# A change to a kernel

A Trainium2 kernel in Tile. Each change is traced through the code before it is run; then its result is given, and at the end why.

## The inputs

From the reference program:

~~~python
D_MODEL = 1024
BATCH = 1
SEQ = 512
DEPTH = 1
RET_HEADS = 4
RET_HEAD_DIM = 128
ATT_HEADS = 4
ATT_HEAD_DIM = 128
IDX_HEADS = 8
IDX_DIM = 64
RET_WIDTH = RET_HEADS * RET_HEAD_DIM
ATT_WIDTH = ATT_HEADS * ATT_HEAD_DIM
MIX_WIDTH = RET_WIDTH + ATT_WIDTH
FFN_HIDDEN = -(-(8 * D_MODEL) // (3 * 256)) * 256
TOPK_MAX = 256
ROPE_THETA = 10000.0
RET_CHUNK = 128
IDX_BLOCK = 128
ATT_BLOCK = 32
LN_EPS = 1e-5
DEEPNORM_ALPHA = (2.0 * DEPTH) ** 0.25
DEEPNORM_BETA = (8.0 * DEPTH) ** -0.25
IN_SIZES = (RET_WIDTH, RET_WIDTH, RET_WIDTH, RET_WIDTH,
            ATT_WIDTH, ATT_WIDTH, ATT_WIDTH,
            IDX_HEADS * IDX_DIM, IDX_DIM, IDX_HEADS)
IN_COLS = sum(IN_SIZES)
IN_SPLITS = tuple(int(s) for s in np.cumsum(IN_SIZES)[:-1])
kernel_name = "hybrid_retention_dsa_deepnorm"
_drawn_inputs = setup_inputs
def setup_inputs(seed: int = 0) -> dict:
    key = jax.random.key(seed)
    ks = jax.random.split(key, 12)
    f32 = jnp.float32
    x = jax.random.normal(ks[0], (BATCH, SEQ, D_MODEL), f32)
    start = jax.random.randint(ks[1], (BATCH, 1), 0, 4096, dtype=jnp.int32)
    positions = (start + jnp.arange(SEQ, dtype=jnp.int32)[None, :]).astype(jnp.int32)
    w_in = jax.random.normal(ks[2], (DEPTH, D_MODEL, IN_COLS), f32) * D_MODEL ** -0.5
    ret_gn_gain = 1.0 + 0.02 * jax.random.normal(ks[3], (DEPTH, RET_WIDTH), f32)
    w_out = jax.random.normal(ks[4], (DEPTH, MIX_WIDTH, D_MODEL), f32) * (MIX_WIDTH ** -0.5 * DEEPNORM_BETA)
    ln_mix_gain = 1.0 + 0.02 * jax.random.normal(ks[5], (DEPTH, D_MODEL), f32)
    ln_mix_bias = 0.02 * jax.random.normal(ks[6], (DEPTH, D_MODEL), f32)
    w_gate_up = jax.random.normal(ks[7], (DEPTH, D_MODEL, 2 * FFN_HIDDEN), f32) * D_MODEL ** -0.5
    w_down = jax.random.normal(ks[8], (DEPTH, FFN_HIDDEN, D_MODEL), f32) * (FFN_HIDDEN ** -0.5 * DEEPNORM_BETA)
    ln_ffn_gain = 1.0 + 0.02 * jax.random.normal(ks[9], (DEPTH, D_MODEL), f32)
    ln_ffn_bias = 0.02 * jax.random.normal(ks[10], (DEPTH, D_MODEL), f32)
    return {"x": x, "positions": positions, "w_in": w_in, "ret_gn_gain": ret_gn_gain,
            "w_out": w_out, "ln_mix_gain": ln_mix_gain, "ln_mix_bias": ln_mix_bias,
            "w_gate_up": w_gate_up, "w_down": w_down,
            "ln_ffn_gain": ln_ffn_gain, "ln_ffn_bias": ln_ffn_bias}
def setup_inputs(seed=0):
    import zlib
    import numpy as np
    out = dict(_drawn_inputs(seed))
    spreads = {}
    factors = {}
    for name, (base, spread) in spreads.items():
        noise = np.random.default_rng([zlib.crc32(name.encode()), seed]).standard_normal(out[name].shape)
        drawn = base * np.exp(spread * noise) if base else spread * noise
        out[name] = __import__('jax').numpy.asarray(drawn.astype(out[name].dtype))
    for name, factor in factors.items():
        out[name] = (out[name] * factor).astype(out[name].dtype)
    return out
~~~

## The kernel

This version passes the check below.

~~~python
import math
from contextlib import ExitStack
import numpy as np
import concourse.bass as bass
import concourse.tile as tile
from concourse import mybir
from concourse._compat import with_exitstack
F32 = mybir.dt.float32
F32R = mybir.dt.float32r
I32 = mybir.dt.int32
AF = mybir.ActivationFunctionType
ALU = mybir.AluOpType
P = 128
S = 512
D = 1024
KT = D // P
NB = S // P
FH = 2816
NF = FH // P
HEADS = 4
IH = 8
TOPK = 128
EPS = 1e-5
ALPHA = 2.0 ** 0.25
ATT_SCALE = 128.0 ** -0.5
IDX_SCALE = (64.0 ** -0.5) * float(np.float32(8.0 ** -0.5))
MASKED = -3.0e38
TAKEN = -3.4e38
TAKEN_EDGE = -3.35e38
NEG = -1.0e30
MAGIC = 12582912.0
TWO_PI = 2.0 * math.pi
MANUAL = False
BIG = TWO_PI * 4096.0
def _parts(value, cuts):
    out, rest = [], value
    for c in cuts:
        q = math.floor(rest / 2.0 ** c) * 2.0 ** c
        out.append(q)
        rest -= q
    return out, rest
BIG_PARTS, BIG_REST = _parts(BIG, (8, 1, -6, -13, -20))
PI_PARTS, PI_REST = _parts(TWO_PI, (-9, -21))
BIG_TAIL = BIG - BIG_PARTS[0] - BIG_PARTS[1] - BIG_PARTS[2]
@with_exitstack
def hybrid_layer_kernel(ctx: ExitStack, tc: tile.TileContext, xT, x, pos, w0, wf, wt, wo,
                        wgu, wd, gng, lmg, lmb, lfg, lfb, ident_d, cols_d, masks_d, decay_d, out):
    nc = tc.nc
    V, A, G, T = nc.vector, nc.scalar, nc.gpsimd, nc.tensor
    const = ctx.enter_context(tc.tile_pool(name="const", bufs=1))
    big = ctx.enter_context(tc.tile_pool(name="big", bufs=1))
    wp = ctx.enter_context(tc.tile_pool(name="wp", bufs=3))
    tp = ctx.enter_context(tc.tile_pool(name="tp", bufs=14))
    sp = ctx.enter_context(tc.tile_pool(name="sp", bufs=6))
    if MANUAL:
        ctx.enter_context(tc.manual_schedule())
    psp = ctx.enter_context(tc.tile_pool(name="psp", bufs=4, space=bass.MemoryType.PSUM))
    def psd(name):
        return psp.tile([P, 512], F32, tag="d", name=name)
    def psu(name):
        return psp.tile([P, 512], F32, tag="u", name=name)
    def tmp(name, dt=F32):
        return tp.tile([P, 512], dt, tag="t", name=name)
    def unit(tag, name, dt=F32):
        return big.tile([P, 4, S], dt, tag=tag, name=name)
    def dma(dst, src):
        nc.sync.dma_start(dst, src)
    def row(v, n):
        return bass.AP(tensor=v.tensor, offset=v.offset, ap=[[0, P], [1, n]])
    def split(eng_lo, hi, lo, src):
        A.copy(hi, src)
        eng_lo.tensor_tensor(lo, src, hi.bitcast(F32), op=ALU.subtract)
    def mm3(acc, lh, ll, rh, rl, first, last):
        T.matmul(acc, lhsT=lh, rhs=rh, start=first, stop=False)
        T.matmul(acc, lhsT=lh, rhs=rl, start=False, stop=False)
        T.matmul(acc, lhsT=ll, rhs=rh, start=False, stop=last)
    xh2 = [unit(f"X{i}", f"xh{i}", F32R) for i in range(2)]
    xl2 = [unit(f"X{2 + i}", f"xl{i}", F32R) for i in range(2)]
    xh = [xh2[kt // 4][:, kt % 4] for kt in range(KT)]
    xl = [xl2[kt // 4][:, kt % 4] for kt in range(KT)]
    cols = const.tile([P, 4], F32, name="cols")
    pos_i = tp.tile([P, S], I32, tag="t", name="pos_i")
    w0r, xr = [], []
    for kt in range(KT):
        r = wp.tile([P, 640], F32, tag="raw", name=f"w0r{kt}")
        q = tmp(f"xr{kt}")
        nc.scalar.dma_start(q, xT[kt]) if kt == 0 else dma(q, xT[kt])
        dma(r, w0[kt])
        w0r.append(r)
        xr.append(q)
        if kt == 1:
            dma(cols, cols_d)
            dma(pos_i, row(pos, S))
    ident = const.tile([P, P], F32, name="ident")
    masks = const.tile([P, 2, P], F32, name="masks")
    dma(ident, ident_d)
    dma(masks, masks_d)
    tables = unit("s7", "tables")
    CT, ST, CI, SI = (tables[:, i] for i in range(4))
    def rotary_tables():
        ang = tmp("ang")
        rr = tmp("rr")
        hh = tmp("hh")
        kk = tmp("kk")
        V.tensor_copy(rr, pos_i)
        V.tensor_scalar(ang, rr, cols[:, 0:1], None, op0=ALU.mult)
        V.tensor_scalar(hh, ang, 1.0 / BIG, MAGIC, op0=ALU.mult, op1=ALU.add)
        V.tensor_scalar(hh, hh, MAGIC, None, op0=ALU.subtract)
        def sub_mul(dst, mult, const_, src):
            V.scalar_tensor_tensor(dst, in0=mult, scalar=-const_, in1=src, op0=ALU.mult, op1=ALU.add)
        for c in BIG_PARTS[:3]:
            sub_mul(ang, hh, c, ang)
        sub_mul(rr, hh, BIG_TAIL, ang)
        V.tensor_scalar(kk, rr, 1.0 / TWO_PI, MAGIC, op0=ALU.mult, op1=ALU.add)
        V.tensor_scalar(kk, kk, MAGIC, None, op0=ALU.subtract)
        sub_mul(ang, kk, PI_PARTS[0], ang)
        sub_mul(ang, hh, BIG_PARTS[3], ang)
        sub_mul(ang, hh, BIG_PARTS[4], ang)
        sub_mul(ang, kk, PI_PARTS[1], ang)
        sub_mul(ang, hh, BIG_REST, ang)
        sub_mul(ang, kk, PI_REST, ang)
        V.tensor_scalar(kk, ang, 1.0 / TWO_PI, MAGIC, op0=ALU.mult, op1=ALU.add)
        V.tensor_scalar(kk, kk, MAGIC, None, op0=ALU.subtract)
        sub_mul(ang, kk, TWO_PI, ang)
        A.activation(ST, ang, AF.Sin, scale=cols[:, 1:2])
        A.activation(rr, ang, AF.Abs)
        A.activation(CT, rr, AF.Sin, scale=-1.0, bias=cols[:, 2:3])
        for q in range(4):
            nc.scalar.dma_start(CI[32 * q:32 * q + 32], CT[0:64:2])
            nc.scalar.dma_start(SI[32 * q:32 * q + 32], ST[64 * (q // 2):64 * (q // 2) + 64:2])
    acc0 = [psd(f"acc0_{i}") for i in range(4)] + [psu("acc0_4")]
    for kt in range(KT):
        wh = wp.tile([P, 640], F32R, tag="wh", name=f"w0h{kt}")
        wl = wp.tile([P, 640], F32R, tag="wl", name=f"w0l{kt}")
        if kt == 0:
            V.tensor_copy(wh, w0r[kt])
            A.copy(xh[kt], xr[kt])
            V.tensor_tensor(wl, w0r[kt], wh.bitcast(F32), op=ALU.subtract)
            G.tensor_tensor(xl[kt], xr[kt], xh[kt].bitcast(F32), op=ALU.subtract)
        else:
            split(V if kt % 2 else G, xh[kt], xl[kt], xr[kt])
            split(V, wh, wl, w0r[kt])
        if kt == 1:
            rotary_tables()
        for p, (a, b) in enumerate(((wh, xh), (wl, xh), (wh, xl))):
            for i in range(5):
                o = 0 if i == 0 else P
                T.matmul(acc0[i][:, o:], lhsT=a[:, i * P:i * P + P], rhs=b[kt][:, o:],
                         start=(kt == 0 and p == 0), stop=(kt == KT - 1 and p == 2))
    def rope(dst, src, ct, st, lo=0):
        t1 = tmp("rt1")
        t2 = tmp("rt2")
        n = slice(lo, S)
        V.tensor_tensor(t1[:, n], src[:, n], ct[:, n], op=ALU.mult)
        V.tensor_tensor(t2[0:64, n], src[64:128, n], st[64:128, n], op=ALU.mult)
        V.tensor_tensor(t2[64:128, n], src[0:64, n], st[0:64, n], op=ALU.mult)
        if dst is not None:
            G.tensor_tensor(dst, t1[:, n], t2[:, n], op=ALU.add)
        return t1, t2
    M = S - P
    qa = big.tile([P, 4, M], F32R, tag="s4", name="qa")
    qb = big.tile([P, 4, M], F32R, tag="s5", name="qb")
    ql = big.tile([P, 4, M], F32R, tag="s6", name="ql")
    kk3 = big.tile([P, 3, S], F32R, tag="s8", name="kk3")
    kh, kl = kk3[:, 0], (kk3[:, 1], kk3[:, 2])
    iwr = tmp("iwr")
    iw = const.tile([P, NB, IH], F32, name="iw")
    def index_rope():
        G.memset(kk3[:, 1:].bitcast(F32), 0.0)
        A.activation(iwr, acc0[0], AF.Copy, scale=IDX_SCALE)
        t1, t2 = rope(None, acc0[0], CI, SI)
        ks = tmp("ks")
        G.tensor_tensor(ks, t1, t2, op=ALU.add)
        for b in (0, 64):
            for i in range(2):
                d = slice(b + 32 * i, b + 32 * i + 32)
                s = slice(b, b + 32)
                A.copy(kh[d], ks[s])
            V.tensor_tensor(kl[0][s], ks[s], kh[s].bitcast(F32), op=ALU.subtract)
            V.tensor_tensor(kl[1][d], ks[s], kh[s].bitcast(F32), op=ALU.subtract)
        yield
        for i in range(4):
            qs = tmp("qs")
            rope(qs[:, P:], acc0[1 + i], CI, SI, P)
            A.copy(qa[:, i], qs[:, P:])
            A.copy(qb[:, i], qs[:, P:])
            G.tensor_tensor(ql[:, i], qs[:, P:], qa[:, i].bitcast(F32), op=ALU.subtract)
            yield
        nc.gpsimd.dma_start(qa[32:64].bitcast(F32), ql[0:32].bitcast(F32))
        nc.gpsimd.dma_start(qa[96:128].bitcast(F32), ql[64:96].bitcast(F32))
        nc.gpsimd.dma_start(qb[0:32].bitcast(F32), ql[32:64].bitcast(F32))
        nc.gpsimd.dma_start(qb[64:96].bitcast(F32), ql[96:128].bitcast(F32))
        iwp = psu("iwp")
        for j in range(1, NB):
            T.transpose(iwp[:, j * P:(j + 1) * P], iwr[:, j * P:(j + 1) * P], ident)
        A.copy(iw[:, 1:], iwp.rearrange("p (j c) -> p j c", c=P)[:, 1:, 32:32 + IH])
        yield
    stream = []
    for c in range(8):
        stream.append((wf[c], "GG"))
        if c == 7:
            stream += [(wt[1, i], "GG") for i in range(2)]
    stream += [(wt[g, i], "GG") for g in (2, 0) for i in range(2)]
    for pair in range(2):
        stream += [(wo[c], "VG") for c in range(4)]
    stream += [(wgu[f], "VV") for f in range(NF)]
    stream += [(wd[c], "VV") for c in range(NF // 2)]
    ready, taken, raws = [], [0], {}
    def prepare():
        k = len(ready)
        if k >= 2 * len(stream):
            return
        src, engs = stream[k // 2]
        if k % 2 == 0:
            raws[0] = wp.tile([P, 2, 1024], F32, tag="raw", name=f"raw{k // 2}")
            dma(raws[0], src)
        h = wp.tile([P, 1024], F32R, tag="wh", name=f"wh{k}")
        l = wp.tile([P, 1024], F32R, tag="wl", name=f"wl{k}")
        split(V if engs[k % 2] == "V" else G, h, l, raws[0][:, k % 2])
        ready.append((h, l))
    def weight(ahead=2):
        k = taken[0]
        taken[0] += 1
        while len(ready) < min(k + 1 + ahead, 2 * len(stream)):
            prepare()
        return ready[k]
    akT = unit("s0", "akT")
    aqT = unit("s1", "aqT")
    rkT = unit("s2", "rkT")
    rqT = unit("s3", "rqT")
    feats = [akT, aqT, rkT, rqT]
    gnb = const.tile([P, S], F32, name="gnb")
    dma(gnb, row(gng, S))
    def proj_feature(c):
        for i in range(2):
            h, l = weight()
            acc = psd(f"pf{c}_{i}")
            for kt in range(KT):
                cs = slice(kt * P, kt * P + P)
                mm3(acc, h[:, cs], l[:, cs], xh[kt], xl[kt], kt == 0, kt == KT - 1)
            rope(feats[c // 2][:, 2 * (c % 2) + i], acc, CT, ST)
            yield
    tok = {}
    def proj_token(g):
        tok[g] = unit(("s4", "s5", "s6")[g], ("av", "rv", "grg")[g])
        accs = [psd(f"pt{g}_{b}") for b in range(NB)]
        for c in range(4):
            h, l = weight()
            for b in range(NB):
                bs = slice(b * P, b * P + P)
                for k in range(2):
                    kt = 2 * c + k
                    ks = slice(k * S, k * S + S)
                    mm3(accs[b], xh[kt][:, bs], xl[kt][:, bs], h[:, ks], l[:, ks], kt == 0, kt == KT - 1)
                if c == 3:
                    if g == 2:
                        sg = tmp("sg")
                        A.activation(sg, accs[b], AF.Silu)
                        G.tensor_tensor(tok[g][:, b], sg, gnb, op=ALU.mult)
                    else:
                        A.copy(tok[g][:, b], accs[b])
            yield
    score = unit("s9", "score")
    def logits(j):
        n = (j + 1) * P
        acc = score[:, j]
        qs = slice((j - 1) * P, j * P)
        for h in range(IH):
            lp = psu(f"lg{j}_{h}")
            q = (qa, qb)[h % 2][:, h // 2, qs]
            T.matmul(lp[:, :n], lhsT=q, rhs=kh[:, :n], start=True, stop=False)
            T.matmul(lp[:, :n], lhsT=q, rhs=kl[h % 2][:, :n], start=False, stop=True)
            rl = tmp("rl")
            A.activation(rl[:, :n], lp[:, :n], AF.Relu)
            wcol = iw[:, j, h:h + 1]
            if h == 0:
                V.tensor_scalar(acc[:, :n], rl[:, :n], wcol, 0.0, op0=ALU.mult, op1=ALU.add)
            else:
                V.scalar_tensor_tensor(acc[:, :n], in0=rl[:, :n], scalar=wcol, in1=acc[:, :n], op0=ALU.mult, op1=ALU.add)
        d = slice(j * P, n)
        V.tensor_tensor(acc[:, d], acc[:, d], masks[:, 0], op=ALU.add)
    def topk(j):
        n = (j + 1) * P
        a = score[:, j, :n]
        for it in range(TOPK // 8):
            m8 = sp.tile([P, 8], F32, tag="m8", name="m8")
            V.max(m8, a)
            V.match_replace(out=a, in_to_replace=m8, in_values=a, imm_value=TAKEN)
            yield
        V.tensor_scalar(a, a, TAKEN_EDGE, NEG, op0=ALU.is_gt, op1=ALU.mult)
        yield
    def chain(*its):
        for it in its:
            yield from it
    def interleave(main, *sides):
        credit = [0.0] * len(sides)
        for _ in main:
            for i, (it, ratio) in enumerate(sides):
                credit[i] += ratio
                while credit[i] >= 1.0 and next(it, "end") != "end":
                    credit[i] -= 1.0
    def drain(it):
        for _ in it:
            pass
    half = const.tile([P, 4], F32, name="half")
    G.memset(half, -0.5)
    def rstd_of(var, n):
        e = sp.tile([P, 4], F32, tag="ve", name="ve")
        r = sp.tile([P, 4], F32, tag="rs", name="rs")
        V.tensor_scalar(e[:, :n], var, EPS, None, op0=ALU.add)
        G.tensor_tensor(r[:, :n], e[:, :n], half[:, :n], op=ALU.pow)
        return r
    mixt = {}
    def put_mix(g, b, src):
        bs = slice(b * P, b * P + P)
        s3 = src.rearrange("p (k c) -> p k c", c=P)
        mh, ml = mixt[g]
        A.copy(mh[:, :, bs], s3)
        V.tensor_tensor(ml[:, :, bs], s3, mh[:, :, bs].bitcast(F32), op=ALU.subtract)
    rt = {}
    def ret_score(b, h):
        sc = psu(f"rs{b}_{h}")
        n = (b + 1) * P
        for d in range(b + 1):
            j = b - d
            T.matmul(sc[:, d * P:(d + 1) * P], lhsT=rkT[:, h, j * P:(j + 1) * P],
                     rhs=rqT[:, h, b * P:(b + 1) * P], start=True, stop=True)
        st = tmp("rst")
        V.tensor_tensor(st[:, :n], sc[:, :n], rt["decay"][:, h, :n], op=ALU.mult)
        rt[b, h] = st
    def ret_inner(b, h):
        if h == 0:
            rt[b] = psu(f"ri{b}")
        hs = slice(h * P, h * P + P)
        for d in range(b + 1):
            T.matmul(rt[b][:, hs], lhsT=rt[b, h][:, d * P:(d + 1) * P], rhs=tok[1][:, b - d, hs],
                     start=(d == 0), stop=(d == b))
    def ret_norm(b):
        st = sp.tile([P, 4, 6], F32, tag="st", name="st")
        mv = sp.tile([P, 4, 2], F32, tag="mv", name="mv")
        for h in range(HEADS):
            V.bn_stats(st[:, h], rt[b][:, h * P:(h + 1) * P])
        for h in range(HEADS):
            V.bn_aggr(mv[:, h], st[:, h])
        r = rstd_of(mv[:, :, 1], 4)
        z = tmp("rz")
        for h in range(HEADS):
            hs = slice(h * P, h * P + P)
            V.tensor_scalar(z[:, hs], rt[b][:, hs], mv[:, h, 0:1], r[:, h:h + 1], op0=ALU.subtract, op1=ALU.mult)
        rt[b] = z
    def ret_gate(b):
        zz = tmp("rzz")
        V.tensor_tensor(zz, rt[b], tok[2][:, b], op=ALU.mult)
        zp = psu(f"rz{b}")
        for h in range(HEADS):
            hs = slice(h * P, h * P + P)
            T.transpose(zp[:, hs], zz[:, hs], ident)
        put_mix(0, b, zp)
    def retention():
        units = [(b, h) for b in range(NB) for h in range(HEADS)]
        for i in range(len(units) + 1):
            if i < len(units):
                ret_score(*units[i])
            if i >= 1:
                ret_inner(*units[i - 1])
                if units[i - 1][1] == HEADS - 1:
                    ret_norm(units[i - 1][0])
            yield
    at = {}
    def att_score(b, h):
        n = (b + 1) * P
        sc = psu(f"as{b}_{h}")
        T.matmul(sc[:, :n], lhsT=aqT[:, h, b * P:n], rhs=akT[:, h, :n], start=True, stop=True)
        bias = masks[:, 1] if b == 0 else score[:, b, :n]
        st = tmp("ast")
        mx = sp.tile([P, 4], F32, tag="mx", name="mx")
        V.tensor_tensor_reduce(out=st[:, :n], in0=sc[:, :n], in1=bias, scale=1.0, scalar=-3.0e38,
                               op0=ALU.add, op1=ALU.max, accum_out=mx[:, 0:1])
        V.tensor_scalar(mx[:, 1:2], mx[:, 0:1], -ATT_SCALE, None, op0=ALU.mult)
        e = tmp("ae")
        A.activation(e[:, :n], st[:, :n], AF.Exp, scale=ATT_SCALE, bias=mx[:, 1:2], accum_out=mx[:, 2:3])
        V.reciprocal(mx[:, 3:4], mx[:, 2:3])
        p = tmp("ap")
        V.tensor_scalar(p[:, :n], e[:, :n], mx[:, 3:4], None, op0=ALU.mult)
        at[b, h] = p
    def att_tr(b, h):
        n = (b + 1) * P
        pt = psu(f"apt{b}_{h}")
        for j in range(b + 1):
            js = slice(j * P, j * P + P)
            T.transpose(pt[:, js], at[b, h][:, js], ident)
        pts = tmp("apts")
        A.copy(pts[:, :n], pt[:, :n])
        at[b, h] = pts
    def att_pv(b, h):
        if h == 0:
            at[b] = psu(f"ao{b}")
        hs = slice(h * P, h * P + P)
        for j in range(b + 1):
            T.matmul(at[b][:, hs], lhsT=tok[0][:, j, hs], rhs=at[b, h][:, j * P:(j + 1) * P],
                     start=(j == 0), stop=(j == b))
        if h == HEADS - 1:
            put_mix(1, b, at[b])
    def scores(b):
        for h in range(HEADS):
            att_score(b, h)
    def values(b):
        for i in range(HEADS + 1):
            if i < HEADS:
                att_tr(b, i)
            if i >= 1:
                att_pv(b, i - 1)
    ir = index_rope()
    next(ir)
    interleave(chain(*[proj_feature(c) for c in range(4)]), (ir, 1.0))
    drain(ir)
    for j in range(1, NB):
        logits(j)
    tk = chain(topk(1), topk(2), topk(3))
    interleave(chain(*[proj_feature(c) for c in range(4, 8)], proj_token(1)), (tk, 3.0))
    rt["decay"] = unit("s7", "decay")
    dma(rt["decay"], decay_d)
    mixt[0] = unit("s8", "mrh", F32R), unit("s10", "mrl", F32R)
    rets = retention()
    interleave(proj_token(2), (tk, 3.0), (rets, 2.0))
    interleave(proj_token(0), (tk, 3.0), (rets, 2.3))
    drain(tk)
    drain(rets)
    mixt[1] = unit("X0", "mah", F32R), unit("X1", "mal", F32R)
    x1p = [big.tile([P, 2, D], F32, tag=f"X{2 + i}", name=f"x1_{i}") for i in range(2)]
    x1 = [x1p[b // 2][:, b % 2] for b in range(NB)]
    gb = big.tile([P, 2, D], F32, tag="s2", name="gbm")
    for b in range(NB):
        dma(x1[b], x[b * P:(b + 1) * P])
    for i, v in enumerate((lmg, lmb)):
        dma(gb[:, i], row(v, D))
    def norm(y, halves, g, store=None):
        st = sp.tile([P, 2, 6], F32, tag="lst", name="lst")
        mv = sp.tile([P, 2], F32, tag="lmv", name="lmv")
        for i in range(2):
            cs = slice(i * S, i * S + S)
            V.scalar_tensor_tensor(y[:, cs], in0=y[:, cs], scalar=ALPHA, in1=halves[i], op0=ALU.mult, op1=ALU.add)
            V.bn_stats(st[:, i], y[:, cs])
        V.bn_aggr(mv, st)
        r = rstd_of(mv[:, 1:2], 1)
        for i in range(2):
            cs = slice(i * S, i * S + S)
            V.scalar_tensor_tensor(y[:, cs], in0=y[:, cs], scalar=mv[:, 0:1], in1=g[:, 0, cs], op0=ALU.subtract, op1=ALU.mult)
        for i in range(2):
            cs = slice(i * S, i * S + S)
            V.scalar_tensor_tensor(y[:, cs], in0=y[:, cs], scalar=r[:, 0:1], in1=g[:, 1, cs], op0=ALU.mult, op1=ALU.add)
            if store is not None:
                dma(store[:, cs], y[:, cs])
    yh = [unit(t, f"yh{i}", F32R) for i, t in enumerate(("s3", "s5"))]
    yl = [unit(t, f"yl{i}", F32R) for i, t in enumerate(("s6", "s7"))]
    def turn(b):
        bs = slice(b * P, b * P + P)
        for i in range(2):
            tr = psu(f"tr{b}_{i}")
            for k in range(4):
                T.transpose(tr[:, k * P:(k + 1) * P], x1[b][:, (4 * i + k) * P:(4 * i + k + 1) * P], ident)
            s3 = tr.rearrange("p (k c) -> p k c", c=P)
            A.copy(yh[i][:, :, bs], s3)
            V.tensor_tensor(yl[i][:, :, bs], s3, yh[i][:, :, bs].bitcast(F32), op=ALU.subtract)
    accm = {}
    def mix_part(pair, g):
        bl = (2 * pair, 2 * pair + 1)
        if g == 0:
            for b in bl:
                accm[b] = [psd(f"mx{b}_{i}") for i in range(2)]
        mh, ml = mixt[g]
        ws = []
        def go(k, b):
            bs = slice(b * P, b * P + P)
            while len(ws) <= k:
                ws.append(weight(0 if len(ws) == 3 else 1 if len(ws) == 2 else 2))
            h, l = ws[k]
            for i in range(2):
                cs = slice(i * S, i * S + S)
                mm3(accm[b][i], mh[:, k, bs], ml[:, k, bs], h[:, cs], l[:, cs], g == 0 and k == 0, g == 1 and k == 3)
        if g == 0:
            for k in range(4):
                for b in bl:
                    go(k, b)
                yield
        else:
            for k in range(2):
                for b in bl:
                    go(k, b)
            yield
            for b in bl:
                for k in range(2, 4):
                    go(k, b)
                norm(x1[b], accm[b], gb)
                yield
    scores(0)
    ret_gate(0)
    ret_gate(1)
    m = mix_part(0, 0)
    next(m)
    scores(1)
    next(m)
    values(0)
    ret_gate(2)
    next(m)
    scores(2)
    next(m)
    values(1)
    ret_gate(3)
    drain(m)
    m = mix_part(0, 1)
    next(m)
    values(2)
    next(m)
    scores(3)
    drain(m)
    m = mix_part(1, 0)
    next(m)
    turn(0)
    next(m)
    values(3)
    next(m)
    turn(1)
    drain(m)
    drain(mix_part(1, 1))
    gf = big.tile([P, 2, D], F32, tag="s9", name="gbf")
    for i, v in enumerate((lfg, lfb)):
        dma(gf[:, i], row(v, D))
    hu = [unit(t, f"hu{i}") for i, t in enumerate(("s0", "s1", "s4", "s8", "s10", "X0"))]
    def hT(f):
        return hu[f // 4][:, f % 4]
    def gate_up(f, parts):
        ws, accs = [], []
        for i in range(2):
            ws.append(weight(1))
            accs.append((psd if f % 2 else psu)(f"gu{f}_{i}"))
        for lo, hi in parts:
            ts = slice(lo, hi)
            for i in range(2):
                h, l = ws[i]
                for kt in range(KT):
                    cs = slice(kt * P, kt * P + P)
                    mm3(accs[i][:, ts], h[:, cs], l[:, cs], yh[kt // 4][:, kt % 4, ts], yl[kt // 4][:, kt % 4, ts],
                        kt == 0, kt == KT - 1)
            yield
        sg = tmp("fg")
        A.activation(sg, accs[0], AF.Silu)
        V.tensor_tensor(hT(f), sg, accs[1], op=ALU.mult)
    first = [gate_up(f, ((0, 256), (256, 512))) for f in range(1)]
    for g in first:
        next(g)
    turn(2)
    turn(3)
    for g in first:
        drain(g)
    for f in range(1, NF):
        drain(gate_up(f, ((0, S),)))
    accd = [[(psu, psd)[b % 2](f"dn{b}_{i}") for i in range(2)] for b in range(NB)]
    LATE = 3
    late = []
    for c in range(NF // 2):
        for i in range(2):
            f = 2 * c + i
            h, l = weight(2 if f < NF - LATE else 0)
            th = tmp("th", F32R)
            tl = tmp("tl", F32R)
            split(V, th, tl, hT(f))
            if f >= NF - LATE:
                late.append((f, h, l, th, tl))
                continue
            for b in range(NB):
                bs = slice(b * P, b * P + P)
                for n in range(2):
                    cs = slice(n * S, n * S + S)
                    mm3(accd[b][n], th[:, bs], tl[:, bs], h[:, cs], l[:, cs], f == 0, False)
    for b in range(NB):
        bs = slice(b * P, b * P + P)
        for n in range(2):
            cs = slice(n * S, n * S + S)
            for f, h, l, th, tl in late:
                mm3(accd[b][n], th[:, bs], tl[:, bs], h[:, cs], l[:, cs], False, f == NF - 1)
        norm(x1[b], accd[b], gf, out[b * P:(b + 1) * P])
def _constants():
    inv = (10000.0 ** (-np.arange(0, 128, 2) / 128.0)).astype(np.float32)
    cols = np.zeros((P, 4), np.float32)
    cols[:, 0] = np.concatenate([inv, inv])
    cols[:64, 1] = 1.0
    cols[64:, 1] = -1.0
    cols[:, 2] = np.float32(math.pi / 2)
    q = np.arange(P)[:, None]
    k = np.arange(P)[None, :]
    masks = np.zeros((P, 2, P), np.float32)
    masks[:, 0] = np.where(k <= q, 0.0, MASKED)
    masks[:, 1] = np.where(k <= q, 0.0, NEG)
    i = np.arange(S)[None, :]
    j = np.arange(P)[:, None]
    decay = np.zeros((P, HEADS, S), np.float32)
    for h in range(HEADS):
        g = 1.0 - 2.0 ** (-5.0 - h)
        decay[:, h] = np.where(i >= j, g ** np.maximum(i - j, 0) * 128.0 ** -0.5, 0.0)
    return np.eye(P, dtype=np.float32), cols, masks, decay
def _layout(x, positions, w_in, ret_gn_gain, w_out, ln_mix_gain, ln_mix_bias, w_gate_up, w_down,
            ln_ffn_gain, ln_ffn_bias):
    x2 = x[0]
    w = w_in[0]
    rq, rk, rv, rg, aq, ak, av = (w[:, 512 * i:512 * i + 512] for i in range(7))
    iq, ik, iw = w[:, 3584:4096], w[:, 4096:4160], w[:, 4160:4168]
    w0 = np.zeros((D, 640), w.dtype)
    w0[:, 0:32] = ik[:, :32]
    w0[:, 32:40] = iw
    w0[:, 64:96] = ik[:, 32:]
    w0[:, 128:] = iq.reshape(D, 4, 2, 2, 32).transpose(0, 1, 3, 2, 4).reshape(D, 512)
    wf = np.stack([ak, aq, rk, rq]).reshape(4, KT, P, 2, 2, P).transpose(0, 3, 2, 4, 1, 5).reshape(8, P, 2, KT * P)
    wt = np.stack([av, rv, rg]).reshape(3, 2, 4, P, 512).transpose(0, 1, 3, 2, 4)
    wo = w_out[0].reshape(4, 2, P, D).transpose(0, 2, 1, 3)
    wgu = w_gate_up[0].reshape(KT, P, 2, NF, P).transpose(3, 1, 2, 0, 4).reshape(NF, P, 2, KT * P)
    wd = w_down[0].reshape(NF // 2, 2, P, D).transpose(0, 2, 1, 3)
    return [("xT", x2.T.reshape(KT, P, S)), ("x", x2), ("pos", positions[0]), ("w0", w0.reshape(KT, P, 640)),
            ("wf", wf), ("wt", wt), ("wo", wo), ("wgu", wgu), ("wd", wd), ("gng", ret_gn_gain[0]),
            ("lmg", ln_mix_gain[0]), ("lmb", ln_mix_bias[0]), ("lfg", ln_ffn_gain[0]), ("lfb", ln_ffn_bias[0])]
def kernel(**inputs):
    import concourse.bacc as _bacc
    from concourse.bass_utils import run_bass_kernel_spmd as _run
    named = _layout(**{k: np.asarray(v) for k, v in inputs.items()})
    named += list(zip(("ident", "cols", "masks", "decay"), _constants()))
    nc = _bacc.Bacc("TRN2", target_bir_lowering=False, num_devices=1)
    arrays, args = {}, []
    for name, a in named:
        a = np.ascontiguousarray(a)
        arrays[f"in_{name}_dram"] = a
        args.append(nc.dram_tensor(f"in_{name}_dram", a.shape, mybir.dt.from_np(a.dtype), kind="ExternalInput").ap())
    args.append(nc.dram_tensor("out_0_dram", (S, D), F32, kind="ExternalOutput").ap())
    with tile.TileContext(nc) as tc:
        hybrid_layer_kernel(tc, *args)
    r = _run(nc, [arrays], core_ids=[0])
    return r.results[0]["out_0_dram"].reshape(1, S, D)
~~~

## The check

Each version is built for the chip and then run in the instruction-level simulator with its race detector on. The run must end, and the outputs must be finite and agree with the reference within bounds. A version can fail by a data race, a semaphore race, a deadlock, NaN or inf, wrong values, a read of memory that it has not written, or a refusal by the build. The simulator fills memory that was never written with NaN and refuses most reads of bytes that still belong to an earlier tile. Tile gives a tile its slot at its first write; tiles of one tag take their slots in the order in which the code first writes them, while other ready work may be reordered; a deadlock over slots is found when the kernel is built. The race detector takes semaphore waits and drains, with what follows from them, as order. Queue order serves between TensorE's matmuls and transposes, except in the row-tile case below; on another engine it does not order a compute instruction's write after an earlier compute instruction's read, whatever the distance. It also counts as data races, when nothing orders them, two engines on one PSUM bank and 32-partition quadrant, reads included; two matmuls from different row tiles of one tiling mode into one bank and quadrant; and two Pool instructions in which different Q7 cores both read or both write the same 16 partitions, the cores being counted from each operand's start partition. A wait on an engine's compute instruction covers its earlier compute instructions. Most reads of SBUF or PSUM bytes last written under another tensor's name are refused, padding included.

## Change 1, to the kernel above

~~~diff
--- before.py
+++ after.py
@@ -30,7 +30,6 @@
 NEG = -1.0e30
 MAGIC = 12582912.0
 TWO_PI = 2.0 * math.pi
-MANUAL = False
 BIG = TWO_PI * 4096.0
 def _parts(value, cuts):
     out, rest = [], value
@@ -52,8 +51,7 @@
     wp = ctx.enter_context(tc.tile_pool(name="wp", bufs=3))
     tp = ctx.enter_context(tc.tile_pool(name="tp", bufs=14))
     sp = ctx.enter_context(tc.tile_pool(name="sp", bufs=6))
-    if MANUAL:
-        ctx.enter_context(tc.manual_schedule())
+    ctx.enter_context(tc.manual_schedule())
     psp = ctx.enter_context(tc.tile_pool(name="psp", bufs=4, space=bass.MemoryType.PSUM))
     def psd(name):
         return psp.tile([P, 512], F32, tag="d", name=name)
@@ -81,20 +79,22 @@
     cols = const.tile([P, 4], F32, name="cols")
     pos_i = tp.tile([P, S], I32, tag="t", name="pos_i")
     w0r, xr = [], []
-    for kt in range(KT):
+    def load_start(kt):
+        if kt >= KT:
+            return
         r = wp.tile([P, 640], F32, tag="raw", name=f"w0r{kt}")
         q = tmp(f"xr{kt}")
-        nc.scalar.dma_start(q, xT[kt]) if kt == 0 else dma(q, xT[kt])
+        (nc.scalar.dma_start if kt == 0 else dma)(q, xT[kt])
         dma(r, w0[kt])
         w0r.append(r)
         xr.append(q)
-        if kt == 1:
-            dma(cols, cols_d)
-            dma(pos_i, row(pos, S))
+    load_start(0)
+    load_start(1)
+    dma(cols, cols_d)
+    dma(pos_i, row(pos, S))
+    load_start(2)
     ident = const.tile([P, P], F32, name="ident")
     masks = const.tile([P, 2, P], F32, name="masks")
-    dma(ident, ident_d)
-    dma(masks, masks_d)
     tables = unit("s7", "tables")
     CT, ST, CI, SI = (tables[:, i] for i in range(4))
     def rotary_tables():
@@ -102,33 +102,39 @@
         rr = tmp("rr")
         hh = tmp("hh")
         kk = tmp("kk")
+        def sub_mul(dst, mult, const_, src):
+            V.scalar_tensor_tensor(dst, in0=mult, scalar=-const_, in1=src, op0=ALU.mult, op1=ALU.add)
+        def nearest(dst, src, inv):
+            V.tensor_scalar(dst, src, inv, MAGIC, op0=ALU.mult, op1=ALU.add)
+            V.tensor_scalar(dst, dst, MAGIC, None, op0=ALU.subtract)
         V.tensor_copy(rr, pos_i)
         V.tensor_scalar(ang, rr, cols[:, 0:1], None, op0=ALU.mult)
-        V.tensor_scalar(hh, ang, 1.0 / BIG, MAGIC, op0=ALU.mult, op1=ALU.add)
-        V.tensor_scalar(hh, hh, MAGIC, None, op0=ALU.subtract)
-        def sub_mul(dst, mult, const_, src):
-            V.scalar_tensor_tensor(dst, in0=mult, scalar=-const_, in1=src, op0=ALU.mult, op1=ALU.add)
+        nearest(hh, ang, 1.0 / BIG)
+        yield
         for c in BIG_PARTS[:3]:
             sub_mul(ang, hh, c, ang)
+        yield
         sub_mul(rr, hh, BIG_TAIL, ang)
-        V.tensor_scalar(kk, rr, 1.0 / TWO_PI, MAGIC, op0=ALU.mult, op1=ALU.add)
-        V.tensor_scalar(kk, kk, MAGIC, None, op0=ALU.subtract)
+        nearest(kk, rr, 1.0 / TWO_PI)
         sub_mul(ang, kk, PI_PARTS[0], ang)
+        yield
         sub_mul(ang, hh, BIG_PARTS[3], ang)
         sub_mul(ang, hh, BIG_PARTS[4], ang)
         sub_mul(ang, kk, PI_PARTS[1], ang)
+        yield
         sub_mul(ang, hh, BIG_REST, ang)
         sub_mul(ang, kk, PI_REST, ang)
-        V.tensor_scalar(kk, ang, 1.0 / TWO_PI, MAGIC, op0=ALU.mult, op1=ALU.add)
-        V.tensor_scalar(kk, kk, MAGIC, None, op0=ALU.subtract)
+        nearest(kk, ang, 1.0 / TWO_PI)
         sub_mul(ang, kk, TWO_PI, ang)
         A.activation(ST, ang, AF.Sin, scale=cols[:, 1:2])
         A.activation(rr, ang, AF.Abs)
         A.activation(CT, rr, AF.Sin, scale=-1.0, bias=cols[:, 2:3])
         for q in range(4):
-            nc.scalar.dma_start(CI[32 * q:32 * q + 32], CT[0:64:2])
-            nc.scalar.dma_start(SI[32 * q:32 * q + 32], ST[64 * (q // 2):64 * (q // 2) + 64:2])
-    acc0 = [psd(f"acc0_{i}") for i in range(4)] + [psu("acc0_4")]
+            dma(CI[32 * q:32 * q + 32], CT[0:64:2])
+            dma(SI[32 * q:32 * q + 32], ST[64 * (q // 2):64 * (q // 2) + 64:2])
+        yield
+    acc0 = [psd("acc0_0")] + [psu(f"acc0_{i}") for i in range(1, 5)]
+    tables_it = rotary_tables()
     for kt in range(KT):
         wh = wp.tile([P, 640], F32R, tag="wh", name=f"w0h{kt}")
         wl = wp.tile([P, 640], F32R, tag="wl", name=f"w0l{kt}")
@@ -140,13 +146,14 @@
         else:
             split(V if kt % 2 else G, xh[kt], xl[kt], xr[kt])
             split(V, wh, wl, w0r[kt])
-        if kt == 1:
-            rotary_tables()
         for p, (a, b) in enumerate(((wh, xh), (wl, xh), (wh, xl))):
-            for i in range(5):
+            for i in (1, 2, 3, 4, 0):
                 o = 0 if i == 0 else P
                 T.matmul(acc0[i][:, o:], lhsT=a[:, i * P:i * P + P], rhs=b[kt][:, o:],
                          start=(kt == 0 and p == 0), stop=(kt == KT - 1 and p == 2))
+        load_start(kt + 3)
+        if kt >= 1:
+            next(tables_it, None)
     def rope(dst, src, ct, st, lo=0):
         t1 = tmp("rt1")
         t2 = tmp("rt2")
@@ -167,32 +174,34 @@
     iw = const.tile([P, NB, IH], F32, name="iw")
     def index_rope():
         G.memset(kk3[:, 1:].bitcast(F32), 0.0)
+        for i in range(4):
+            qs = tmp("qs")
+            rope(qs[:, P:], acc0[1 + i], CI, SI, P)
+            yield
+            A.copy(qa[:, i], qs[:, P:])
+            A.copy(qb[:, i], qs[:, P:])
+            G.tensor_tensor(ql[:, i], qs[:, P:], qa[:, i].bitcast(F32), op=ALU.subtract)
+            yield
+        for d, s in ((qa[32:64], ql[0:32]), (qa[96:128], ql[64:96]), (qb[0:32], ql[32:64]), (qb[64:96], ql[96:128])):
+            nc.gpsimd.dma_start(d.bitcast(F32), s.bitcast(F32))
         A.activation(iwr, acc0[0], AF.Copy, scale=IDX_SCALE)
         t1, t2 = rope(None, acc0[0], CI, SI)
         ks = tmp("ks")
         G.tensor_tensor(ks, t1, t2, op=ALU.add)
+        yield
         for b in (0, 64):
+            s = slice(b, b + 32)
             for i in range(2):
                 d = slice(b + 32 * i, b + 32 * i + 32)
-                s = slice(b, b + 32)
                 A.copy(kh[d], ks[s])
+            yield
             V.tensor_tensor(kl[0][s], ks[s], kh[s].bitcast(F32), op=ALU.subtract)
             V.tensor_tensor(kl[1][d], ks[s], kh[s].bitcast(F32), op=ALU.subtract)
-        yield
-        for i in range(4):
-            qs = tmp("qs")
-            rope(qs[:, P:], acc0[1 + i], CI, SI, P)
-            A.copy(qa[:, i], qs[:, P:])
-            A.copy(qb[:, i], qs[:, P:])
-            G.tensor_tensor(ql[:, i], qs[:, P:], qa[:, i].bitcast(F32), op=ALU.subtract)
-            yield
-        nc.gpsimd.dma_start(qa[32:64].bitcast(F32), ql[0:32].bitcast(F32))
-        nc.gpsimd.dma_start(qa[96:128].bitcast(F32), ql[64:96].bitcast(F32))
-        nc.gpsimd.dma_start(qb[0:32].bitcast(F32), ql[32:64].bitcast(F32))
-        nc.gpsimd.dma_start(qb[64:96].bitcast(F32), ql[96:128].bitcast(F32))
+            yield
         iwp = psu("iwp")
         for j in range(1, NB):
             T.transpose(iwp[:, j * P:(j + 1) * P], iwr[:, j * P:(j + 1) * P], ident)
+        yield
         A.copy(iw[:, 1:], iwp.rearrange("p (j c) -> p j c", c=P)[:, 1:, 32:32 + IH])
         yield
     stream = []
@@ -230,20 +239,43 @@
     rqT = unit("s3", "rqT")
     feats = [akT, aqT, rkT, rqT]
     gnb = const.tile([P, S], F32, name="gnb")
-    dma(gnb, row(gng, S))
+    def const_loads():
+        dma(ident, ident_d)
+        dma(masks, masks_d)
+        dma(gnb, row(gng, S))
+    pending = []
+    def settle():
+        while pending:
+            pending.pop(0)()
+    def dense(items, evac, group=8):
+        for n, item in enumerate(items):
+            item()
+            if n == 0:
+                settle()
+            if n % group == group - 1:
+                yield
+        pending.append(evac)
     def proj_feature(c):
         for i in range(2):
             h, l = weight()
             acc = psd(f"pf{c}_{i}")
-            for kt in range(KT):
-                cs = slice(kt * P, kt * P + P)
-                mm3(acc, h[:, cs], l[:, cs], xh[kt], xl[kt], kt == 0, kt == KT - 1)
-            rope(feats[c // 2][:, 2 * (c % 2) + i], acc, CT, ST)
-            yield
+            def items(acc=acc, h=h, l=l):
+                for kt in range(KT):
+                    cs = slice(kt * P, kt * P + P)
+                    yield lambda: mm3(acc, h[:, cs], l[:, cs], xh[kt], xl[kt], kt == 0, kt == KT - 1)
+            yield from dense(items(), lambda i=i, acc=acc: rope(feats[c // 2][:, 2 * (c % 2) + i], acc, CT, ST), 3)
     tok = {}
     def proj_token(g):
-        tok[g] = unit(("s4", "s5", "s6")[g], ("av", "rv", "grg")[g])
         accs = [psd(f"pt{g}_{b}") for b in range(NB)]
+        def evac(b):
+            if b == 0:
+                tok[g] = unit(("s4", "s5", "s6")[g], ("av", "rv", "grg")[g])
+            if g == 2:
+                sg = tmp("sg")
+                A.activation(sg, accs[b], AF.Silu)
+                G.tensor_tensor(tok[g][:, b], sg, gnb, op=ALU.mult)
+            else:
+                A.copy(tok[g][:, b], accs[b])
         for c in range(4):
             h, l = weight()
             for b in range(NB):
@@ -252,31 +284,33 @@
                     kt = 2 * c + k
                     ks = slice(k * S, k * S + S)
                     mm3(accs[b], xh[kt][:, bs], xl[kt][:, bs], h[:, ks], l[:, ks], kt == 0, kt == KT - 1)
+                settle()
                 if c == 3:
-                    if g == 2:
-                        sg = tmp("sg")
-                        A.activation(sg, accs[b], AF.Silu)
-                        G.tensor_tensor(tok[g][:, b], sg, gnb, op=ALU.mult)
-                    else:
-                        A.copy(tok[g][:, b], accs[b])
-            yield
+                    pending.append(lambda b=b: evac(b))
+                if b != 1:
+                    yield
     score = unit("s9", "score")
     def logits(j):
         n = (j + 1) * P
         acc = score[:, j]
         qs = slice((j - 1) * P, j * P)
-        for h in range(IH):
-            lp = psu(f"lg{j}_{h}")
-            q = (qa, qb)[h % 2][:, h // 2, qs]
-            T.matmul(lp[:, :n], lhsT=q, rhs=kh[:, :n], start=True, stop=False)
-            T.matmul(lp[:, :n], lhsT=q, rhs=kl[h % 2][:, :n], start=False, stop=True)
-            rl = tmp("rl")
-            A.activation(rl[:, :n], lp[:, :n], AF.Relu)
-            wcol = iw[:, j, h:h + 1]
-            if h == 0:
-                V.tensor_scalar(acc[:, :n], rl[:, :n], wcol, 0.0, op0=ALU.mult, op1=ALU.add)
-            else:
-                V.scalar_tensor_tensor(acc[:, :n], in0=rl[:, :n], scalar=wcol, in1=acc[:, :n], op0=ALU.mult, op1=ALU.add)
+        prev = None
+        for h in range(IH + 1):
+            if h < IH:
+                lp = psu(f"lg{j}_{h}")
+                q = (qa, qb)[h % 2][:, h // 2, qs]
+                T.matmul(lp[:, :n], lhsT=q, rhs=kh[:, :n], start=True, stop=False)
+                T.matmul(lp[:, :n], lhsT=q, rhs=kl[h % 2][:, :n], start=False, stop=True)
+                rl = tmp("rl")
+                A.activation(rl[:, :n], lp[:, :n], AF.Relu)
+            if h >= 1:
+                wcol = iw[:, j, h - 1:h]
+                if h == 1:
+                    V.tensor_scalar(acc[:, :n], prev[:, :n], wcol, 0.0, op0=ALU.mult, op1=ALU.add)
+                else:
+                    V.scalar_tensor_tensor(acc[:, :n], in0=prev[:, :n], scalar=wcol, in1=acc[:, :n], op0=ALU.mult, op1=ALU.add)
+            prev = rl
+            yield
         d = slice(j * P, n)
         V.tensor_tensor(acc[:, d], acc[:, d], masks[:, 0], op=ALU.add)
     def topk(j):
@@ -292,13 +326,18 @@
     def chain(*its):
         for it in its:
             yield from it
-    def interleave(main, *sides):
-        credit = [0.0] * len(sides)
+    def pace(it, r):
+        credit = 0.0
+        while True:
+            credit += r
+            while credit >= 1.0:
+                credit -= 1.0
+                next(it, None)
+            yield
+    def run(main, *sides):
         for _ in main:
-            for i, (it, ratio) in enumerate(sides):
-                credit[i] += ratio
-                while credit[i] >= 1.0 and next(it, "end") != "end":
-                    credit[i] -= 1.0
+            for s in sides:
+                next(s, None)
     def drain(it):
         for _ in it:
             pass
@@ -351,10 +390,12 @@
     def ret_gate(b):
         zz = tmp("rzz")
         V.tensor_tensor(zz, rt[b], tok[2][:, b], op=ALU.mult)
+        rt[b] = zz
+    def ret_turn(b):
         zp = psu(f"rz{b}")
         for h in range(HEADS):
             hs = slice(h * P, h * P + P)
-            T.transpose(zp[:, hs], zz[:, hs], ident)
+            T.transpose(zp[:, hs], rt[b][:, hs], ident)
         put_mix(0, b, zp)
     def retention():
         units = [(b, h) for b in range(NB) for h in range(HEADS)]
@@ -362,9 +403,16 @@
             if i < len(units):
                 ret_score(*units[i])
             if i >= 1:
-                ret_inner(*units[i - 1])
-                if units[i - 1][1] == HEADS - 1:
-                    ret_norm(units[i - 1][0])
+                b, h = units[i - 1]
+                ret_inner(b, h)
+                if h == HEADS - 1:
+                    ret_norm(b)
+            yield
+    def gating():
+        for b in range(NB):
+            ret_gate(b)
+            yield
+            ret_turn(b)
             yield
     at = {}
     def att_score(b, h):
@@ -404,26 +452,31 @@
     def scores(b):
         for h in range(HEADS):
             att_score(b, h)
+            if h % 2:
+                yield
     def values(b):
         for i in range(HEADS + 1):
             if i < HEADS:
                 att_tr(b, i)
             if i >= 1:
                 att_pv(b, i - 1)
+            yield
+    const_loads()
+    lg = chain(*[logits(j) for j in range(1, NB)])
+    tk = chain(topk(1), topk(2), topk(3))
     ir = index_rope()
-    next(ir)
-    interleave(chain(*[proj_feature(c) for c in range(4)]), (ir, 1.0))
+    run(chain(*[proj_feature(c) for c in range(4)]), ir)
     drain(ir)
-    for j in range(1, NB):
-        logits(j)
-    tk = chain(topk(1), topk(2), topk(3))
-    interleave(chain(*[proj_feature(c) for c in range(4, 8)], proj_token(1)), (tk, 3.0))
+    run(chain(proj_feature(4), proj_feature(5)), pace(lg, 2.25))
+    drain(lg)
+    run(chain(proj_feature(6), proj_feature(7)), pace(tk, 1.5))
+    run(proj_token(1), pace(tk, 1.5))
     rt["decay"] = unit("s7", "decay")
     dma(rt["decay"], decay_d)
     mixt[0] = unit("s8", "mrh", F32R), unit("s10", "mrl", F32R)
     rets = retention()
-    interleave(proj_token(2), (tk, 3.0), (rets, 2.0))
-    interleave(proj_token(0), (tk, 3.0), (rets, 2.3))
+    run(proj_token(2), pace(tk, 1.0), pace(rets, 0.8))
+    run(proj_token(0), pace(tk, 1.0), pace(rets, 0.8))
     drain(tk)
     drain(rets)
     mixt[1] = unit("X0", "mah", F32R), unit("X1", "mal", F32R)
@@ -482,47 +535,33 @@
             for k in range(4):
                 for b in bl:
                     go(k, b)
+                settle()
                 yield
         else:
             for k in range(2):
                 for b in bl:
                     go(k, b)
-            yield
+                settle()
+                yield
             for b in bl:
                 for k in range(2, 4):
                     go(k, b)
-                norm(x1[b], accm[b], gb)
+                settle()
+                pending.append(lambda b=b: norm(x1[b], accm[b], gb))
                 yield
-    scores(0)
-    ret_gate(0)
-    ret_gate(1)
-    m = mix_part(0, 0)
-    next(m)
-    scores(1)
-    next(m)
-    values(0)
-    ret_gate(2)
-    next(m)
-    scores(2)
-    next(m)
-    values(1)
-    ret_gate(3)
-    drain(m)
-    m = mix_part(0, 1)
-    next(m)
-    values(2)
-    next(m)
-    scores(3)
-    drain(m)
-    m = mix_part(1, 0)
-    next(m)
+    settle()
+    gat = gating()
+    for b in range(NB):
+        next(gat), next(gat)
+    drain(scores(0))
+    for dense_part, side, rate in ((mix_part(0, 0), chain(values(0), scores(1), values(1)), 3.0),
+                                   (mix_part(0, 1), chain(scores(2), values(2)), 2.0),
+                                   (mix_part(1, 0), chain(scores(3), values(3)), 2.0)):
+        run(dense_part, pace(side, rate))
+        drain(side)
     turn(0)
-    next(m)
-    values(3)
-    next(m)
     turn(1)
-    drain(m)
-    drain(mix_part(1, 1))
+    run(mix_part(1, 1))
     gf = big.tile([P, 2, D], F32, tag="s9", name="gbf")
     for i, v in enumerate((lfg, lfb)):
         dma(gf[:, i], row(v, D))
@@ -542,19 +581,22 @@
                     cs = slice(kt * P, kt * P + P)
                     mm3(accs[i][:, ts], h[:, cs], l[:, cs], yh[kt // 4][:, kt % 4, ts], yl[kt // 4][:, kt % 4, ts],
                         kt == 0, kt == KT - 1)
-            yield
-        sg = tmp("fg")
-        A.activation(sg, accs[0], AF.Silu)
-        V.tensor_tensor(hT(f), sg, accs[1], op=ALU.mult)
-    first = [gate_up(f, ((0, 256), (256, 512))) for f in range(1)]
-    for g in first:
-        next(g)
+                if i == 0:
+                    settle()
+            yield
+        def act():
+            sg = tmp("fg")
+            A.activation(sg, accs[0], AF.Silu)
+            V.tensor_tensor(hT(f), sg, accs[1], op=ALU.mult)
+        pending.append(act)
+    g = gate_up(0, ((0, 256), (256, 512)))
+    next(g)
     turn(2)
     turn(3)
-    for g in first:
-        drain(g)
+    drain(g)
     for f in range(1, NF):
         drain(gate_up(f, ((0, S),)))
+    settle()
     accd = [[(psu, psd)[b % 2](f"dn{b}_{i}") for i in range(2)] for b in range(NB)]
     LATE = 3
     late = []
~~~

### Trace

1. The diff, in order.
 - `tc.manual_schedule()` is now always entered, so code order fixes the schedule.
 - `load_start` issues the `w0r`/`xr` loads three ahead (tags `raw`, `t`).
 - `rotary_tables` becomes a generator, and its CI/SI copies move to the sync queue.
 - `acc0_1..3` move to PSUM tag `u`, where `acc0_4` already was, and `acc0_0` stays in `d`.
 - `index_rope` handles queries first, then keys.
 - `const_loads` loads `ident`, `masks` and `gnb` later.
 - `pending`/`settle`/`dense` defer PSUM evacuations in `proj_feature` and `proj_token`.
 - `logits` becomes a generator with a one-step lag.
 - `pace`/`run` replace `interleave`, and `ret_gate` is split from `ret_turn`.
 - `scores` and `values` yield.
 - `mix_part` and `gate_up` defer `norm` and the activation.

2. Start-up loads. `raw` has 3 slots: loads 0, 1, 2 fill them, and `load_start(3)` runs after kt=0, when `w0r[0]` has had its last reader. At kt=4 load 7 takes the slot of kt=4; from kt=5 `kt >= KT` returns. Tag `t` holds 3 `xr`, `pos_i` and `ang rr hh kk`: 8 of 14. The rotary generator has 5 yields, advanced at kt=1..7, so the last section, with the `dma(CI...)` copies, runs at kt=5. By then load 7 is already issued on sync, so the copies hold back no load that kt=5..7 needs. CI and SI are written before `index_rope` reads them.

3. Constants. `ident` is first read by the `iwp` transposes, `masks` by `logits`, `gnb` by `proj_token(2)`. `const_loads()` stands before the first `run`, so each has its writer first.

4. `index_rope`. Does `d` still mean the second half in `kl[1][d]`? After the inner loop i=1, so d is 32..64 for b=0 and 96..128 for b=64, while `s` is 0..32 and 64..96. The values match the old ones. `kk3[:, 1:]` is zeroed at the first step. The reads of `acc0[1..4]` start at column 128, which the matmuls wrote. `iwp` is the fifth `u` tile and comes after all four ropes, so slots are free.

5. Are deferred lambdas bound to stale values? In `items`, the lambda reads `kt` and `cs` late, but `item()` runs before the generator moves on. The evacuation binds `i` and `acc`; `evac(b)` and the norm lambda bind `b`. These hold the right tiles.

6. `d` slots through the projections (4 slots). `acc0_0` is alive until the ninth step of `ir`. Beside it live one current `pf` tile and one awaiting evacuation: 3 in total, because `settle()` runs after item 0. At `proj_token(1)`, `pf7_1` plus `pt1_0` are alive, then `settle()` frees `pf7_1`, and `pt1_1..3` fit. At c=3 each b settles the preceding b, so only `pt1_3` is pending when `pt2_0` takes the slot of `pt1_0`; its own `settle()` frees `pt1_3` before `pt2_3`. In this function the settle is inside the b loop, and the count stays at 4.

7. Renamed slots. `tok[1]` takes s5 after `qb`'s last read, since `drain(lg)` precedes it. `decay` takes s7 after the last rope on CT/ST: that of `pf7_1`, settled at the start of `proj_token(1)`. `mixt[0]` takes s8 after the logits. `tok[1][:, 3]` is evacuated at the first settle of `proj_token(2)`, ahead of the first retention step. Before gating an explicit `settle()` covers `pt0_3`.

8. `u` and `t` counts in the mixing phase. `ri` plus `rs` is 2 banks; `ao` plus `apt` or `as` is 2. Tag `t` holds at most four `rz` plus a few `rst`, later four `p` plus temporaries. Both stay under their limits.

9. Weights in `mix_part`. With `weight(2)`, index k+2 is prepared when k-1 has had all its matmuls. In g=1, indices 1, 2 and 3 live together, which is 3 slots; `weight(1)` and `weight(0)` add none. This closes.

10. `d` slots in `mix_part`. Pair 0 takes `mx0_0, mx0_1, mx1_0, mx1_1`: all four. In `mix_part(0, 1)`:
 - b=0: matmuls, `settle()`, then `pending.append(lambda b=b: norm(...))` for block 0.
 - b=1: matmuls, `settle()` emits norm 0, then norm 1 is appended; the generator ends.

 Nothing in `drain(side)` calls `settle()`. So norm 1, the only reader of `mx1_*`, is still unemitted when `mix_part(1, 0)` begins.

11. Does `mix_part(1, 0)` emit it in time? The lines are `for b in bl: go(k, b)`, then `settle()` outside that loop. `go(0, 2)` first writes `mx2_0` and `mx2_1`, taking the two slots norm 0 released. `go(0, 3)` first writes `mx3_0`: alive are `mx1_0, mx1_1, mx2_0, mx2_1`, four of four. Block 2 cannot give up its banks until `mix_part(1, 1)` and its norm. Block 1 gives up its banks only through norm 1, emitted by the `settle()` after `go(0, 3)`. The write that needs the slot precedes in code the reads that free it.

12. Could norm 1 overtake? Its VectorE work depends only on finished `mx1` sums and not on `mx3`, so a scheduler free to reorder could place it first; no data cycle exists. Yet `manual_schedule` now fixes code order. In that order the first write of `mx3_0` cannot get a slot, and the releasing instructions stand behind it. Whether the builder walks each engine separately is not in the printed lines.

13. The remaining places. `mix_part(1, 1)` leaves norm 3 pending; `gate_up(0)` writes `u`, then settles before `turn(3)`. `turn(2)` has norm 2, settled at b=3. `gate_up(1)` takes two free `d` slots, and each later f settles its predecessor during its own i=0. The `settle()` before `accd` frees everything for eight accumulators. The second part of `gate_up(0)` starts a new group in a bank whose first group is complete; the Trainium skill's PSUM page says `first_mm` clears bits and not data, so the finished half stands.

14. Weighing. Dataflow, names and values close everywhere. The one count that exceeds its pool is tag `d` at the start of the second mixing pair: a fifth live tile is asked for before the code that frees one. With the order fixed by hand, a slot deadlock reported at build time is the likely first failure. A pass remains possible if engines are walked independently, since VectorE could then reach norm 1.

Verdict before the run: it deadlocks (chance of passing: 37 in 100).

### Result

The version passed the check.

## Why change 1 passed

A near version read memory that it had not written, or went out of bounds:

~~~text
RuntimeError: Attempt to read data for sbuf tensor score_336 (id: 62) accessed memory that's uninitialized
~~~

From that version to this one:

~~~diff
--- before.py
+++ after.py
@@ -31,5 +31,4 @@
 MAGIC = 12582912.0
 TWO_PI = 2.0 * math.pi
-MANUAL = True
 BIG = TWO_PI * 4096.0
 def _parts(value, cuts):
@@ -466,6 +465,9 @@
     lg = chain(*[logits(j) for j in range(1, NB)])
     tk = chain(topk(1), topk(2), topk(3))
-    run(chain(*[proj_feature(c) for c in range(4)]), index_rope())
+    ir = index_rope()
+    run(chain(*[proj_feature(c) for c in range(4)]), ir)
+    drain(ir)
     run(chain(proj_feature(4), proj_feature(5)), pace(lg, 2.25))
+    drain(lg)
     run(chain(proj_feature(6), proj_feature(7)), pace(tk, 1.5))
     run(proj_token(1), pace(tk, 1.5))
@@ -553,7 +555,9 @@
         next(gat), next(gat)
     drain(scores(0))
-    run(mix_part(0, 0), pace(chain(values(0), scores(1), values(1)), 3.0))
-    run(mix_part(0, 1), pace(chain(scores(2), values(2)), 2.0))
-    run(mix_part(1, 0), pace(chain(scores(3), values(3)), 2.0))
+    for dense_part, side, rate in ((mix_part(0, 0), chain(values(0), scores(1), values(1)), 3.0),
+                                   (mix_part(0, 1), chain(scores(2), values(2)), 2.0),
+                                   (mix_part(1, 0), chain(scores(3), values(3)), 2.0)):
+        run(dense_part, pace(side, rate))
+        drain(side)
     turn(0)
     turn(1)
~~~

The place most likely to break is the hand-over from `logits` to `topk`. `logits` is now a generator with nine yields per block, 27 for three, and the mask add stands after each block's last yield, so 28 advances finish it. Each `proj_feature` yields twice per `i`, so `proj_feature(4)` and `proj_feature(5)` give eight rounds, and `pace(lg, 2.25)` makes 18 advances. At the 18th, `logits(2)` is at its ninth yield without its mask add, and `logits(3)` has not begun. `drain(lg)` emits the rest before `topk` starts.

The near version has the same 2.25 pacing without that line, and nothing later advances `lg`. Its `topk(3)` would then run `V.max` over `score[:, 3, :n]` with no writer. The message names `score_336` as uninitialized; the reader is likely that `V.max`. The missing mask for block 2 would also give wrong scores there (not run apart).

`drain(ir)` in the same hunk has nothing left to emit: 15 yields against 16 rounds.

The rule, from the code, is that a paced generator emits only the advances it gets. That an unwritten read is refused comes from the message.

On a chip. No chip run of this version is shown, and a pass in the simulator leaves that open.

The trace in hindsight. Steps 12 and 14 went wrong. Step 12 itself found that norm 1 depends only on finished sums, then took "`manual_schedule` now fixes code order" to mean one global order over all engines. Nothing printed says so. Norm 1's work on VectorE and Pool needs nothing from the `mx3_0` matmul, so per-engine order leaves no cycle: TensorE waits for the bank and the norm frees it. The pass refutes the predicted build deadlock; that the builder keeps only per-engine order is the likely reading.

Step 10's count of four live `d` tiles is right, and the passing version has that shape, without a fault.

The real risk went uncounted. Step 7 quotes `drain(lg)` only to free `qb`'s slot; no step set 8 × 2.25 = 18 advances against the 28 that `logits` needs, nor asked who writes `score[:, 3]` before `topk(3)`. Step 9's slot count and step 4's index check stand.

To carry over. When straight-line code becomes a paced generator, count its yields, and the code after the last one, against the advances it gets, and find the drain that finishes it before its first reader. Before calling a slot deadlock under a manual schedule, check that the releasing instruction on its own engine really waits for the blocked one.
